# Two-layer hybrid trunk of state-space, pooling and squared-ReLU feed-forward blocks

A Trainium2 kernel in raw Bass, and a series of changes to it. Each change is traced through the code, then its result is given.

Every engine except SP runs a `Fori` over the two layers; SP streams weight blocks into two `raw` slots, which Act and Vector split into `whi` and `wlo`. PE forms each product from three operand pairs per K block into one of two PSUM tiles, and `tile_done` and `tile_free` pass those tiles between PE and their readers, 96 tiles a layer. Act makes squares, table functions and high parts, Vector makes low parts, scans and sums, and Pool makes rotation products and issues DMAs, several of them through the DRAM buffers `ua_dram`, `bt_dram`, `cy_dram` and `k_dram`. Semaphores are never reset, so the waits inside the layer loops name cumulative counts built from `l`. The class `Steps` numbers an engine's own dependent instructions, 112 a turn on Vector and 179 on Pool.

## The inputs

The reference program's inputs, by name, type and shape:

~~~text
x_prompt: float32 [1, 1024, 1024]
x_sample: float32 [1, 64, 1024]
state_ssm_re: float32 [2, 1, 32, 64]
state_ssm_im: float32 [2, 1, 32, 64]
state_pool: float32 [2, 1, 15, 512]
g_mix: float32 [2, 1024]
g_ffn: float32 [2, 1024]
w_in: float32 [2, 1024, 1024]
ssm_lambda_re: float32 [2, 32, 64]
ssm_lambda_im: float32 [2, 32, 64]
ssm_log_dt: float32 [2, 32]
ssm_b_re: float32 [2, 32, 64, 16]
ssm_b_im: float32 [2, 32, 64, 16]
ssm_c_re: float32 [2, 32, 16, 64]
ssm_c_im: float32 [2, 32, 16, 64]
ssm_d: float32 [2, 512]
w_glu: float32 [2, 512, 512]
w_pool: float32 [2, 4, 128, 128]
pool_scale: float32 [2, 512]
w_out: float32 [2, 1024, 1024]
w_ff1: float32 [2, 1024, 4096]
w_ff2: float32 [2, 4096, 1024]
g_final: float32 [1024]
~~~

## The kernel

This version passes the check below. Parts that the changes do not touch are left out, as marked.

~~~python
from contextlib import ExitStack
import numpy as np
import concourse.bass as bass
from concourse import mybir
F32 = mybir.dt.float32
F32R = mybir.dt.float32r
ALU = mybir.AluOpType
ACT = mybir.ActivationFunctionType
P = 128
DM = 1024
LAYERS = 2
SEQ, DSEQ = 1024, 64
BLK = 8
JP, JS = SEQ // BLK, DSEQ // BLK
J = JP + JS
T = BLK * J
KD = DM // P
KA = 4
DFF = 4 * DM
GROUPS, CH, ST = 32, 16, 64
GP = GROUPS // 2
EPS = 1e-5
CHUNKS = ((0, 3), (3, 6), (6, 8))
WIDE = 3 * J
B_WIN, B_WOB, B_GLU, B_WOA, B_FF = 0, 8, 12, 14, 18
FFC = DFF // P // KD
NB = B_FF + 2 * KD * FFC
T_WIN, T_POOL, T_WOB, T_GLU, T_WOA, T_FF = 0, 8, 12, 20, 24, 32
NT = T_FF + 2 * KD * FFC
S_SUM1, S_PREP, S_DRIVE, S_SUM2 = 0, 3, 19, 35
NS = 38
NM = 17
C_LRE, C_LIM, C_LDT = 0, 16, 32
C_M = 48
C_BRE = C_M + NM * GP
C_BIM, C_CRE, C_CIM = C_BRE + 256, C_BRE + 512, C_BRE + 768
C_ID = C_BRE + 1024
C_HIST = C_ID + 128
C_RC = C_HIST + 64
NPP = C_RC + 64
L_FFN, L_NEXT, L_SCALE, NLP = 0, 8, 16, 20
D_D, D_INIT, ND = 0, 32, 64
TWO_PI = 6.283185307179586
# ... lines 44 to 46 left out
MAGIC = 12582912.0
def hybrid_trunk(nc, x_in, w_blocks, w_pool, prep_in, gain0, layer_in, dstate_in,
                 y_out, pool_out, ssm_out):
    x_hist = nc.dram_tensor("x_kept", (LAYERS + 1, KD, P, T), F32, kind="Internal").ap()
    ua_dram = nc.dram_tensor("ua_dram", (KA * P, BLK, J), F32, kind="Internal").ap()
    ya_dram = nc.dram_tensor("ya_dram", (KA * P, BLK, J), F32, kind="Internal").ap()
    bt_dram = nc.dram_tensor("bt_dram", (P, GP, 2, P), F32, kind="Internal").ap()
    cy_dram = nc.dram_tensor("cy_dram", (P, GP, 2, P), F32, kind="Internal").ap()
    k_dram = nc.dram_tensor("k_dram", (CH, GROUPS, 240), F32, kind="Internal").ap()
    with ExitStack() as ctx:
        base = ((nc.sbuf_base + 31) // 32) * 32
        words = (nc.sbuf_usable_end - base) // 4
        def at(name, offset, shape, dt=F32):
            assert offset + int(np.prod(shape[1:])) <= words, name
            return nc.alloc_sbuf_tensor_at(name, list(shape), dt, offset=base + 4 * offset)
        def sem(name):
            return ctx.enter_context(nc.semaphore(name))
# ... lines 64 to 67 left out
        H = KD * T
# ... lines 69 to 80 left out
        G = 3 * H
# ... lines 82 to 109 left out
        pt = at("prep_products", o + 2176, [P, 2, 576])
        kst = at("k_stage", o + 3328, [CH, 4, P])
        R = G + 2 * H
        raw = at("w_raw", R, [P, 2, 1024])
        whi = at("w_high", R + 2048, [P, 2, 1024], F32R)
        wlo = at("w_low", R + 4096, [P, 2, 1024], F32R)
        A = R + 6144
# ... lines 117 to 124 left out
        S = A + 3264
# ... lines 126 to 131 left out
        ps = [ctx.enter_context(nc.psum_tensor(f"tile{i}", [P, 3, 512], F32)) for i in range(2)]
        sm = [ctx.enter_context(nc.psum_tensor(f"small{i}", [P, 512], F32)) for i in range(2)]
        raw_landed = [sem(f"raw_landed{i}") for i in range(2)]
        whi_made = sem("whi_made")
        wlo_made = sem("wlo_made")
        tile_done = sem("tile_done")
        tile_free = sem("tile_free")
        small_done = sem("small_done")
        small_free = sem("small_free")
# ... lines 141 to 157 left out
        pe_passed = sem("pe_passed")
        pool_passed = sem("pool_passed")
        x_quart = sem("x_quart")
        y_quart = sem("y_quart")
        bt_out = sem("bt_out")
        cy_out = sem("cy_out")
        k_out = sem("k_out")
        zero_set = sem("zero_set")
        k_zero = sem("k_zero")
        ua_out = sem("ua_out")
        ublk_in = sem("ublk_in")
        hist_made = sem("hist_made")
        hist_out_s = sem("hist_out_s")
        diff_made = sem("diff_made")
        wp_in = sem("wp_in")
# ... lines 173 to 182 left out
        st_p = sem("st_p")
        fin_made = sem("fin_made")
        fin_out = sem("fin_out")
        ya_out = [sem(f"ya_out{i}") for i in range(4)]
# ... lines 187 to 193 left out
        sq_v = sem("sq_v")
        ghi_made = sem("ghi_made")
        hid_made = sem("hid_made")
        y_made = sem("y_made")
        y_out_s = sem("y_out_s")
        def tile_of(t, m):
            return t[:, bass.ds(m, 1), :].rearrange("p a n -> p (a n)")
        def f32(ap):
            return ap.bitcast(F32)
        def halves(tile, flat, also=()):
            yield (tile[:, 0:2, 0:WIDE], flat[:, 0:2 * WIDE].rearrange("p (c n) -> p c n", c=2),
                   *(a[:, 0:2 * WIDE].rearrange("p (c n) -> p c n", c=2) for a in also))
            yield (tile[:, 2, 0:2 * J], flat[:, 2 * WIDE:T], *(a[:, 2 * WIDE:T] for a in also))
        class Steps:
            def __init__(self, eng, semaphore):
                self.eng, self.sem, self.base, self.n = eng, semaphore, 0, 0
            def __call__(self, ins):
                ins.then_inc(self.sem, 1)
                self.n += 1
            def wait(self):
                self.eng.wait_ge(self.sem, self.base + self.n)
            def enter(self, i, per_turn):
                self.saved = (self.base, self.n)
                self.base, self.n = self.base + self.n + i * per_turn, 0
            def leave(self, turns, per_turn):
                assert self.n == per_turn, (self.n, per_turn)
                self.base, self.n = self.saved[0], self.saved[1] + turns * per_turn
        def quarter(t, q, *rest):
            return t[(slice(None), slice(4 * q, 4 * q + 4), *rest)]
        def rotate(step, tensor_tensor, tmp, q, src, dst, shift, sign, told=None):
            for a, n in ((0, JP - shift), (JP, JS - shift)):
                cos, sin = (quarter(rot[:, i], q, slice(0, n)) for i in range(2))
                re, im = (quarter(src, q, i, slice(a, a + n)) for i in range(2))
                t0, t1 = (tmp[:, i, 0:4 * n].rearrange("p (g j) -> p g j", j=n) for i in range(2))
                for ri, (u, w_, op) in enumerate(((re, im, ALU.subtract if sign > 0 else ALU.add),
                                                  (im, re, ALU.add if sign > 0 else ALU.subtract))):
                    step.wait()
                    step(tensor_tensor(t0, cos, u, ALU.mult))
                    step(tensor_tensor(t1, sin, w_, ALU.mult))
                    step.wait()
                    ins = tensor_tensor(quarter(dst, q, ri, slice(a + shift, a + shift + n)), t0, t1, op)
                    if told is not None and a and ri:
                        ins.then_inc(told, 1)
                    else:
# ... lines 238 to 240 left out
        def _(sp):
            sp.dma_start(g0[:, :], gain0).then_inc(const_in, 16)
            for s in range(2):
                sp.dma_start(raw[:, s, :], w_blocks[s]).then_inc(raw_landed[s], 16)
            with sp.Fori(1, LAYERS * NB // 2 + 1) as i:
                for s in range(2):
                    b = 2 * i + s
                    sp.wait_ge(wlo_made, b - 1)
                    sp.dma_start(raw[:, s, :], w_blocks[bass.ds(b, 1)].rearrange("a p n -> (a p) n")).then_inc(raw_landed[s], 16)
            sp.wait_ge(raw_landed[0], 16 * (LAYERS * NB // 2 + 1))
            sp.wait_ge(raw_landed[1], 16 * (LAYERS * NB // 2 + 1))
        @block.tensor
        def _(pe):
            def product(tile, slot, half, n_k, xh, xl, ready=None):
                for k in range(n_k):
                    if ready:
                        ready(k)
                    for n, (wt, xt) in enumerate(((whi, xh), (whi, xl), (wlo, xh))):
                        lhs = wt[:, slot, (half * n_k + k) * P:(half * n_k + k + 1) * P]
                        for c, (a, b) in enumerate(CHUNKS):
                            last = pe.matmul(ps[tile][:, c, 0:(b - a) * J], lhs, xt[:, k, a * J:b * J],
                                             start=(k == 0 and n == 0), stop=(k == n_k - 1 and n == 2))
                last.then_inc(tile_done, 1)
            def tile_at(n):
                pe.wait_ge(tile_free, n + 1)
            def block_at(b):
                pe.wait_ge(wlo_made, b + 1)
            def small_at(n):
                pe.wait_ge(small_free, n + 1)
            def sum_part(s, c, first, phase_no):
                a, b = CHUNKS[c]
                small_at(first + s + c)
                pe.wait_ge(sq_added, 7 * phase_no + 7)
                pe.matmul(sm[(s + c) % 2][:, 0:(b - a) * J], ones[:, :], rms[:, a * J:b * J],
                          start=True, stop=True).then_inc(small_done, 1)
            pe.wait_ge(ones_set, 1)
            with pe.Fori(0, LAYERS) as l:
                LB, LT, LS = l * NB, l * NT, l * NS
                def prep(q):
# ... lines 280 to 289 left out
                    for gl in range(2):
                        small_at(LS + s + 2 + gl)
                        pe.sem_inc(pe_passed, 1)
                        rows = slice(ST * gl, ST * gl + ST)
                        for g in range(4):
# ... lines 295 to 299 left out
                for t in range(KD):
                    tile_at(LT + t)
                    block_at(LB + t)
                    def ready(k):
                        if t == 0:
                            pe.wait_ge(h_made, l * 16 + k + 1)
                        if t == 1 and k == 2:
                            sum_part(S_SUM1, 2, LS, 2 * l)
                    product(t % 2, t % 2, 0, KD, hhi, hlo, ready)
# ... lines 309 to 315 left out
                for i in range(KA):
# ... lines 317 to 319 left out
                    for c, (a, b) in enumerate(CHUNKS):
                        out = ps[i % 2][:, c, 0:(b - a) * J].rearrange("p (t j) -> p t j", j=J)
                        pe.matmul(out[:, :, 0:JP], wp[:, k, :], ub[:, k, a:b, 2:2 + JP], start=True, stop=True)
                        mm = pe.matmul(out[:, :, JP:J], wp[:, k, :], ub[:, k, a:b, JP + 4:J + 4],
                                       start=True, stop=True)
                    mm.then_inc(tile_done, 1)
                def half_blocks(b0, t0, i, xh, xl, ready):
                    block_at(LB + b0 + i)
                    for h in range(2):
                        tile_at(LT + t0 + 2 * i + h)
                        product(h, i % 2, h, KA, xh, xl, ready if i == 0 and h == 0 else None)
                for i in range(4):
                    half_blocks(B_WOB, T_WOB, i, ybh, ybl,
                                lambda k: pe.wait_ge(tile_free, LT + T_POOL + KA + 2))
                    if i == 0:
                        pe.wait_ge(bt_in, 16 * (l + 1))
# ... lines 336 to 368 left out
                def ff_tile(slot, n, xh, xl, ready=None):
                    tile_at(LT + T_FF + n)
                    block_at(LB + B_FF + n)
                    product(slot, slot, 0, KD, xh, xl, ready)
                def ff2(c, m, odd):
                    ff_tile(odd, 16 * c + 8 + m, ghi, glo,
                            None if odd else lambda k: pe.wait_ge(hid_made, l * 32 + 8 * c + k + 1))
                pe.wait_ge(carry_free, l * GP + GP)
                for m in range(KD):
                    def ready(k):
                        if m == 0:
                            pe.wait_ge(h_made, l * 16 + 8 + k + 1)
                        if m == 1 and k == 2:
                            sum_part(S_SUM2, 2, LS, 2 * l + 1)
                    ff_tile(m % 2, m, hhi, hlo, ready)
# ... lines 384 to 398 left out
        def _(act):
            act.sem_inc(small_free, 2)
            def split_hi(b, s):
                act.wait_ge(raw_landed[s], 16 * (b + 1))
                act.activation(whi[:, s, :], raw[:, s, :], ACT.Copy).then_inc(whi_made, 1)
            def finish(m, phase_no, gain, keep):
                if m > 2:
                    act.wait_ge(sq_added, 7 * phase_no + m - 2)
                dst = (tr, ts)[m % 2] if m else rms
                act.activation(dst[:, :], x[:, m, :], ACT.Square).then_inc(sq_made, 1)
                act.activation(hhi[:, m, :], x[:, m, :], ACT.Copy, scale=gain[:, m:m + 1]).then_inc(hhi_made, 1)
                if keep is not None:
                    act.dma_start(keep, x[:, m, :]).then_inc(x_kept, 16)
            def roots(s, first):
                for c, (a, b) in enumerate(CHUNKS):
                    act.wait_ge(small_done, first + s + c + 1)
                    act.activation(rms[:, a * J:b * J], sm[(s + c) % 2][:, 0:(b - a) * J], ACT.Sqrt,
                                   scale=1.0 / DM, bias=eps_col[:, :]).then_inc(small_free, 1)
            for m in range(KD):
                act.dma_start(x[:, m, :], x_in[m]).then_inc(x_in_s[m], 16)
            split_hi(0, 0)
            act.wait_ge(const_in, 16)
            for m in range(KD):
                act.wait_ge(x_in_s[m], 16)
                finish(m, 0, g0, x_hist[0, m])
            split_hi(0, 1)
            act.wait_ge(ones_set, 1)
            with act.Fori(0, LAYERS) as l:
                LB, LT, LS = l * NB, l * NT, l * NS
                def ahead(b, t):
                    act.wait_ge(tile_done, LT + t + 1)
                    split_hi(l * (NB // 2) + b // 2 + 1, b % 2)
                def prep(q):
                    s = S_PREP + 4 * q
                    for ri in range(2):
                        act.wait_ge(small_done, LS + s + ri + 1)
                        if ri == 0:
                            act.wait_ge(bt_out, 16 * (l * 4 + q))
                        act.activation(btst[:, :, ri, :], sm[(s + ri) % 2][:, :].rearrange("p (g n) -> p g n", n=P),
                                       ACT.Copy).then_inc(small_free, 1)
                    act.wait_ge(small_free, LS + s + 2 + 2)
                    act.dma_start(bt_dram[:, 4 * q:4 * q + 4, :, :], btst[:, :, :, :]).then_inc(bt_out, 16)
                    for hb in range(2):
                        act.wait_ge(small_done, LS + s + 2 + hb + 1)
                        act.wait_ge(k_out, 16 * (l * 8 + 2 * q + hb))
                        act.activation(kst[:, :, :], sm[(s + hb) % 2][0:CH, :].rearrange("p (g n) -> p g n", n=P),
                                       ACT.Copy).then_inc(small_free, 1)
                        act.wait_ge(small_free, LS + s + 2 + hb + 1 + 2)
                        act.dma_start(k_dram[:, 8 * q + hb:8 * q + 8:2, 112:240], kst[:, :, :]).then_inc(k_out, 16)
                roots(S_SUM1, LS)
                ahead(0, 0)
                act.wait_ge(pp_in, 16 * (l + 1))
                act.activation(pa_q[:, 0, :], pp[:, C_LDT:C_LDT + GP], ACT.Exp).then_inc(prep_a, 1)
                act.wait_ge(prep_v, l * 2 + 1)
                act.activation(pa_mag[:, :, :], pa_mag[:, :, :], ACT.Exp).then_inc(prep_a, 1)
                act.activation(pa_s[:, :, :], pa_r[:, :, :], ACT.Sin).then_inc(prep_a, 1)
                act.activation(pa_k[:, :, :], pa_r[:, :, :], ACT.Sin, scale=0.5).then_inc(prep_a, 1)
                for t in range(1, KD):
                    ahead(t, t)
                    q = {2: 0, 3: 1, 5: 2, 7: 3}.get(t)
                    if q is not None:
                        prep(q)
                act.wait_ge(bt_out, 64 * (l + 1))
                act.wait_ge(k_out, 128 * (l + 1))
                act.wait_ge(cy_out, 128 * (l + 1))
                act.wait_ge(diff_made, l * KA + KA)
                act.wait_ge(lp_in, 16 * (l + 1))
                for i in range(KA):
                    k = KA - 1 - i
                    act.wait_ge(tile_done, LT + T_POOL + i + 1)
                    for pt_, out in halves(ps[i % 2], ybh[:, k, :]):
                        ins = act.activation(out, pt_, ACT.Copy, scale=lp[:, L_SCALE + k:L_SCALE + k + 1])
# ... lines 471 to 480 left out
                for q in range(4):
                    act.wait_ge(carry_free, l * GP + 4 * q + 4)
                    for tau in range(BLK):
                        act.dma_start(ya_dram[q * P:(q + 1) * P, tau, :].rearrange("(g c) j -> c g j", c=CH),
                                      ublk[CH * tau:CH * tau + CH, 8 * q:8 * q + 8, :]).then_inc(ya_out[q], 16)
                act.wait_ge(fin_made, 4 * (l + 1))
                for q in range(4):
                    act.wait_ge(ya_out[q], 16 * BLK * (l + 1))
# ... lines 489 to 496 left out
                for m in range(KA):
                    act.wait_ge(tile_done, LT + T_GLU + m + 1)
                    for pt_, out in halves(ps[m % 2], (tr, ts)[m % 2][:, :]):
                        ins = act.activation(out, pt_, ACT.Sigmoid)
                    ins.then_inc(sig_made, 1)
                    if m % 2:
                        ahead(B_GLU + m // 2, T_GLU + m)
                    act.wait_ge(tile_free, LT + T_GLU + m + 1 + 2)
                    act.activation(yah[:, m, :], ya[:, m, :], ACT.Copy).then_inc(yah_made, 1)
                for m in range(KD):
                    act.wait_ge(tile_free, LT + T_WOA + m + 1 + 2)
                    finish(m, 2 * l + 1, lp[:, L_FFN:L_FFN + KD], None)
                    if m % 2:
                        ahead(B_WOA + m // 2, T_WOA + m)
                def hidden(n, c, out):
                    act.wait_ge(tile_free, LT + T_FF + 16 * c + n + 1 + 2)
                    act.activation(out, tr[:, :], ACT.Square).then_inc(ghi_made, 1)
                def ahead_ff(c, n, m2, odd):
                    act.wait_ge(tile_done, LT + T_FF + 16 * c + n + 2 * m2 + odd + 1)
                    split_hi(l * (NB // 2) + (B_FF + n) // 2 + 8 * c + m2 + 1, odd)
                roots(S_SUM2, LS)
# ... lines 518 to 529 left out
                for m in range(KD):
                    act.wait_ge(tile_free, LT + T_FF + 16 * (FFC - 1) + 8 + m + 1 + 2)
                    finish(m, 2 * l + 2, lp[:, L_NEXT:L_NEXT + KD], x_hist[bass.ds(l + 1, 1), m].rearrange("a p n -> (a p) n"))
                    ahead_ff(FFC - 1, 8, m // 2, m % 2)
# ... lines 534 to 538 left out
            act.wait_ge(x_kept, 16 * KD * (LAYERS + 1))
            act.wait_ge(hist_out_s, 16 * LAYERS)
            act.wait_ge(fin_out, 16 * LAYERS)
        @block.vector
        def _(v):
            step = Steps(v, dve)
            v.sem_inc(tile_free, 2)
            def split_lo(b, s):
                v.wait_ge(whi_made, b + 1)
                v.tensor_tensor(wlo[:, s, :], raw[:, s, :], f32(whi[:, s, :]), ALU.subtract).then_inc(wlo_made, 1)
            def low_h(m, n, gain):
                v.wait_ge(hhi_made, n + 1)
                v.scalar_tensor_tensor(hlo[:, m, :], x[:, m, :], gain[:, m:m + 1], f32(hhi[:, m, :]),
                                       ALU.mult, ALU.subtract).then_inc(h_made, 1)
            def inverse(s, first, n):
                for c, (a, b) in enumerate(CHUNKS):
                    v.wait_ge(small_free, first + s + c + 1 + 2)
                    v.reciprocal(rms[:, a * J:b * J], rms[:, a * J:b * J]).then_inc(rstd, 1)
                v.wait_ge(rstd, n + 3)
# ... lines 558 to 566 left out
            with v.Fori(0, LAYERS) as l:
                LB, LT = l * NB, l * NT
                step.enter(l, DVE_STEPS)
                def ahead(b):
                    split_lo(LB + b + 2, b % 2)
                def tt(out, a, b, op):
                    step(v.tensor_tensor(out, a, b, op))
                def ttw(out, a, b, op):
                    step.wait()
                    tt(out, a, b, op)
                def over(ap, n):
                    return ap.unsqueeze(1).broadcast_to([P, n, GP])
# ... lines 579 to 662 left out
                for t in range(KD):
                    v.wait_ge(tile_done, LT + t + 1)
                    if t < KA:
                        for pt_, out, r in halves(ps[t % 2], ua[:, t, :], (rms[:, :],)):
                            ins = v.tensor_tensor(out, pt_, r, ALU.mult)
                        ins.then_inc(tile_free, 1)
                    else:
                        k = KD - 1 - t
                        if t == KA:
                            v.wait_ge(x_kept, 16 * KD * (l + 1))
                            step(v.memset(ub[:, :, :, 0:2], 0.0))
                            step(v.tensor_copy(ub[:, :, :, JP + 2:JP + 4].rearrange("p k t j -> p (k t) j"),
                                               pp[:, C_HIST:C_HIST + 64].rearrange("p (a j) -> p a j", j=2)))
                            step(v.memset(s0[:, :, 0:1], 0.0))
                            step(v.memset(s1[:, :, 0:1], 0.0))
                        for ch, (a, b) in (((0, 2), (0, 6)), ((2, 3), (6, 8))):
                            nt = (b - a) // (ch[1] - ch[0])
                            src = ps[t % 2][:, ch[0]:ch[1], 0:nt * J].rearrange("p c (t j) -> p c t j", j=J)
                            r = rms[:, a * J:b * J].rearrange("p (c t j) -> p c t j", t=nt, j=J)
                            dst = ub[:, k, a:b, :].rearrange("p (c t) j -> p c t j", t=nt)
                            for f, g in ((slice(0, JP), slice(2, JP + 2)), (slice(JP, J), slice(JP + 4, J + 4))):
                                ins = v.tensor_tensor(dst[:, :, :, g], src[:, :, :, f], r[:, :, :, f], ALU.mult)
                        ins.then_inc(tile_free, 1)
                        v.wait_ge(tile_free, LT + t + 1 + 2)
                        if t == KA:
                            v.wait_ge(hist_out_s, 16 * l)
                        for n, e in ((0, JP), (1, J + 2)):
                            ins = v.tensor_copy(hist[:, k, :, n, :], ub[:, k, :, e:e + 2])
                        ins.then_inc(hist_made, 1)
                    ahead(t)
                    if t == 0:
                        prep()
                    if t >= KA:
                        pooled(KD - 1 - t)
                for i in range(KA):
                    k = KA - 1 - i
                    v.wait_ge(ybh_made, l * KA + i + 1)
                    for pt_, out, hi in halves(ps[i % 2], ybl[:, k, :], (f32(ybh[:, k, :]),)):
                        ins = v.scalar_tensor_tensor(out, pt_, lp[:, L_SCALE + k:L_SCALE + k + 1], hi,
                                                     ALU.mult, ALU.subtract)
                    ins.then_inc(tile_free, 1)
                def add_to_x(n, m, tile):
                    v.wait_ge(tile_done, LT + n + 1)
                    for pt_, xt in halves(ps[tile], x[:, m, :] if isinstance(m, int) else tile_of(x, m)):
                        ins = v.tensor_tensor(xt, pt_, xt, ALU.add)
                    ins.then_inc(tile_free, 1)
                def wob(m):
                    v.wait_ge(x_back[m], 16 * (l + 1))
                    add_to_x(T_WOB + m, m, m % 2)
                    if m % 2:
                        ahead(B_WOB + m // 2)
                def pre(q):
                    v.wait_ge(small_free, l * NS + S_DRIVE + 4 * q + 4 + 2)
                    rotate(step, v.tensor_tensor, dtmp, q, w, zh, 0, -1)
                def scan(q):
                    step.wait()
                    for g in range(4 * q, 4 * q + 4):
                        for ri in range(2):
                            v.tensor_tensor_scan(w[:, g, ri, 0:JP], rmag[:, g:g + 1].to_broadcast([P, JP]),
                                                      zh[:, g, ri, 0:JP], 0.0, ALU.mult, ALU.add)
                            ins = v.tensor_tensor_scan(w[:, g, ri, JP:J], rmag[:, g:g + 1].to_broadcast([P, JS]),
                                                      zh[:, g, ri, JP:J], dd[:, D_INIT + ri * GP + g:D_INIT + ri * GP + g + 1],
                                                       ALU.mult, ALU.add)
                    ins.then_inc(scan_v, 1)
                def post(q):
                    v.wait_ge(scan_v, l * 4 + q + 1)
                    rotate(step, v.tensor_tensor, dtmp, q, w, zh, 1, 1)
                    v.memset(quarter(zh, q, slice(None), slice(0, 1)), 0.0)
                    for ri in range(2):
                        ins = v.tensor_copy(quarter(zh, q, ri, slice(JP, JP + 1)),
                                            dd[:, D_INIT + ri * GP + 4 * q:D_INIT + ri * GP + 4 * q + 4].unsqueeze(2))
                    ins.then_inc(st_v, 1)
# ... lines 735 to 738 left out
                v.wait_ge(small_free, l * NS + S_SUM2 + 2)
                v.wait_ge(hist_out_s, 16 * (l + 1))
                wob(2)
                pre(0)
# ... lines 743 to 765 left out
                for m in range(KA):
                    v.wait_ge(sig_made, l * KA + m + 1)
                    v.tensor_tensor(ya[:, m, :], ya[:, m, :], (tr, ts)[m % 2][:, :], ALU.mult).then_inc(tile_free, 1)
                    if m % 2:
                        ahead(B_GLU + m // 2)
# ... lines 771 to 777 left out
                def hidden(n, c, m, s, hi, lo):
                    v.wait_ge(tile_done, LT + T_FF + n + 1)
                    for pt_, out, r in halves(ps[s], tr[:, :], (rms[:, :],)):
                        ins = v.scalar_tensor_tensor(out, pt_, 0.0, r, ALU.max, ALU.mult)
                    ins.then_inc(tile_free, 1)
                    v.wait_ge(tile_free, LT + T_FF + n + 1 + 2)
                    v.tensor_tensor(ts[:, :], tr[:, :], tr[:, :], ALU.mult).then_inc(sq_v, 1)
                    split_lo(LB + B_FF + n + 2, s)
                    v.wait_ge(sq_v, l * 32 + 8 * c + m + 1)
                    v.wait_ge(ghi_made, l * 32 + 8 * c + m + 1)
                    v.tensor_tensor(lo, ts[:, :], f32(hi), ALU.subtract).then_inc(hid_made, 1)
# ... lines 789 to 811 left out
                                       ALU.mult, ALU.mult).then_inc(y_made, 1)
        @block.gpsimd
        def _(pool):
            step = Steps(pool, pool_s)
            def add_squares(phase_no):
                for m in range(1, KD):
                    pool.wait_ge(sq_made, 8 * phase_no + m + 1)
                    if m > 1:
                        pool.wait_ge(sq_added, 7 * phase_no + m - 1)
                    pool.tensor_tensor(rms[:, :], rms[:, :], (tr, ts)[m % 2][:, :], ALU.add).then_inc(sq_added, 1)
            pool.wait_ge(zero_set, 1)
            pool.dma_start(k_dram[:, :, 0:112], zero[:, :].unsqueeze(1).broadcast_to([CH, GROUPS, 112])).then_inc(k_zero, 16)
            pool.wait_ge(k_zero, 16)
            add_squares(0)
            with pool.Fori(0, LAYERS) as l:
                step.enter(l, POOL_STEPS)
                def tt(out, a, b, op):
                    step(pool.tensor_tensor(out, a, b, op))
                def of(dram):
                    return dram[bass.ds(l, 1)].rearrange("a p n -> (a p) n")
                pool.wait_ge(tile_done, l * NT)
                pool.wait_ge(h_made, l * 16 + 8)
                pool.sem_inc(pool_passed, 1)
                pool.dma_start(pp[:, :], of(prep_in)).then_inc(pp_in, 16)
                pool.dma_start(lp[:, :], of(layer_in)).then_inc(lp_in, 16)
                pool.wait_ge(sq_added, 14 * l + 7)
                pool.sem_inc(pool_passed, 1)
                pool.dma_start(wp[:, :, :].rearrange("p k d -> p (k d)"), of(w_pool)).then_inc(wp_in, 16)
                pool.wait_ge(prep_v, l * 2 + 2)
                cr = pp[:, C_CRE:C_CRE + 256].rearrange("p (g c) -> p g c", c=CH)
                ci = pp[:, C_CIM:C_CIM + 256].rearrange("p (g c) -> p g c", c=CH)
                for q in range(4):
                    def powers(a, n):
                        return (t[:, a:a + n, 4 * q:4 * q + 4].rearrange("p m g -> p g m").unsqueeze(3)
                                .broadcast_to([P, 4, n, CH]) for t in (pwr, pwi))
                    def many(a, n):
                        return a[:, 4 * q:4 * q + 4, :].unsqueeze(2).broadcast_to([P, 4, n, CH])
                    def products(n):
                        return (pt[:, i, 0:4 * n * CH].rearrange("p (g m c) -> p g m c", m=n, c=CH)
                                for i in range(2))
                    if q:
# ... lines 853 to 876 left out
                    pool.tensor_tensor(yq[:, ri, :, :, :], t0, t1, ALU.subtract).then_inc(y_quart, 1)
                    pool.wait_ge(y_quart, l * 4 + q + 1)
                    pool.sem_inc(pool_passed, 1)
                    for ri in range(2):
                        pool.dma_start(cy_dram[:, 4 * q:4 * q + 4, ri, :],
                                       yq[:, ri, :, 1:BLK + 1, :].rearrange("p g m c -> p g (m c)")).then_inc(cy_out, 16)
                for t in range(KA):
                    pool.wait_ge(tile_free, l * NT + t + 1 + 2)
                    pool.sem_inc(pool_passed, 1)
                    pool.dma_start(ua_dram[t * P:(t + 1) * P].rearrange("a t j -> a (t j)"), ua[:, t, :]).then_inc(ua_out, 16)
                pool.wait_ge(ua_out, 64 * (l + 1))
                pool.sem_inc(pool_passed, 1)
                for tau in range(BLK):
                    pool.dma_start(ublk[CH * tau:CH * tau + CH, :, :],
                                   ua_dram[:, tau, :].rearrange("(g c) j -> c g j", c=CH)).then_inc(ublk_in, 16)
                pool.wait_ge(hist_made, l * KA + KA)
                pool.sem_inc(pool_passed, 1)
                pool.dma_start(of(pool_out), hist[:, :, :, :, :].rearrange("p k t n j -> p (k t n j)")).then_inc(hist_out_s, 16)
                pool.wait_ge(tile_done, l * NT + KD)
                pool.wait_ge(bt_out, 64 * (l + 1))
                pool.sem_inc(pool_passed, 1)
                pool.dma_start(bt[:, :, :, :], bt_dram).then_inc(bt_in, 16)
                pool.dma_start(dd[:, :], of(dstate_in)).then_inc(dd_in, 16)
                pool.wait_ge(cy_out, 128 * (l + 1))
                pool.sem_inc(pool_passed, 1)
                pool.dma_start(cy[:, :, :, :], cy_dram).then_inc(cy_in, 16)
                pool.wait_ge(k_out, 128 * (l + 1))
                pool.sem_inc(pool_passed, 1)
                for tau in range(BLK):
                    a = CH * (BLK - 1 - tau)
                    pool.dma_start(kin[CH * tau:CH * tau + CH, :, :], k_dram[:, :, a:a + P]).then_inc(kin_in, 16)
                pool.wait_ge(tile_free, l * NT + T_POOL + KA + 2)
                pool.sem_inc(pool_passed, 1)
                for m in range(KD):
                    pool.dma_start(x[:, m, :], x_hist[bass.ds(l, 1), m].rearrange("a p n -> (a p) n")).then_inc(x_back[m], 16)
                pool.wait_ge(hist_out_s, 16 * (l + 1))
                pool.sem_inc(pool_passed, 1)
                for i in range(2):
                    step(pool.tensor_copy(rot[:, i, :, 0:1], phase[:, i, :].unsqueeze(2)))
                n = 1
                while n < JP:
                    step.wait()
                    for a in range(0, GP, 8):
                        g = slice(a, a + 8)
                        t0, t1 = (ptmp[:, i, 0:8 * n].rearrange("p (g j) -> p g j", j=n) for i in range(2))
                        fr, fi = (rot[:, i, g, n - 1:n].broadcast_to([P, 8, n]) for i in range(2))
                        sr, si = (rot[:, i, g, 0:n] for i in range(2))
                        for ri, (u, w_, op) in enumerate(((sr, si, ALU.subtract), (si, sr, ALU.add))):
                            step.wait()
                            tt(t0, u, fr, ALU.mult)
                            tt(t1, w_, fi, ALU.mult)
                            step.wait()
                            if n < JP // 2 or a == 0 or ri == 0:
                                tt(rot[:, ri, g, n:2 * n], t0, t1, op)
                    n *= 2
                pool.tensor_tensor(rot[:, 1, g, JP // 2:JP], t0, t1, ALU.add).then_inc(rot_made, 1)
                pool.wait_ge(rot_made, l + 1)
                pool.wait_ge(small_free, l * NS + S_SUM2 + 2)
                for q in (2, 3):
                    rotate(step, pool.tensor_tensor, ptmp, q, w, zh, 0, -1, pre_p)
                    pool.wait_ge(pre_p, l * 2 + q - 1)
                for q in (2, 3):
                    pool.wait_ge(scan_v, l * 4 + q + 1)
                    rotate(step, pool.tensor_tensor, ptmp, q, w, zh, 1, 1)
                    pool.memset(quarter(zh, q, slice(None), slice(0, 1)), 0.0)
                    for ri in range(2):
                        ins = pool.tensor_copy(quarter(zh, q, ri, slice(JP, JP + 1)),
                                               dd[:, D_INIT + ri * GP + 4 * q:D_INIT + ri * GP + 4 * q + 4].unsqueeze(2))
                    ins.then_inc(st_p, 1)
                    pool.wait_ge(st_p, l * 2 + q - 1)
                for s, (i, j) in enumerate(((JP - 1, JP - 1), (JS - 1, J - 1))):
                    cos, sin = (rot[:, r, :, i:i + 1] for r in range(2))
                    re, im = (w[:, :, r, j:j + 1] for r in range(2))
                    t0, t1 = (ptmp[:, r, 0:GP].unsqueeze(2) for r in range(2))
                    for ri, (u, w_, op) in enumerate(((re, im, ALU.subtract), (im, re, ALU.add))):
                        pool.wait_ge(fin_made, 4 * l + 2 * s + ri)
                        tt(t0, cos, u, ALU.mult)
                        tt(t1, sin, w_, ALU.mult)
                        step.wait()
                        pool.tensor_tensor(fin[:, s, ri, :].unsqueeze(2), t0, t1, op).then_inc(fin_made, 1)
                pool.wait_ge(fin_made, 4 * (l + 1))
                pool.sem_inc(pool_passed, 1)
                pool.dma_start(of(ssm_out), fin[:, :, :, :].rearrange("p s r g -> p (s r g)")).then_inc(fin_out, 16)
                add_squares(2 * l + 1)
                add_squares(2 * l + 2)
                step.leave(LAYERS, POOL_STEPS)
DVE_STEPS = 112
POOL_STEPS = 179
def _frames(xp, xs):
    d = xp.shape[-1]
    a = np.concatenate([xp.reshape(JP, BLK, d), xs.reshape(JS, BLK, d)], axis=0)
    return np.ascontiguousarray(a.transpose(2, 1, 0)).reshape(d // P, P, T)
def _lhs(wt, k0, n_k, m):
    return wt[k0 * P:(k0 + n_k) * P, m * P:(m + 1) * P].reshape(n_k, P, P).transpose(1, 0, 2).reshape(P, n_k * P)
def _pairs(a):
    return np.moveaxis(a.reshape(GP, 2, ST, *a.shape[2:]), 0, 2).reshape(P, GP, *a.shape[2:])
def kernel(**inputs):
# ... lines 974 to 1001 left out
    for l in range(LAYERS):
# ... lines 1003 to 1015 left out
        dstate[l, :, D_D:D_D + GROUPS] = np.tile(d, (BLK, 1))
# ... lines 1017 to 1022 left out
    args = [nc.dram_tensor(n, v.shape, F32, kind="ExternalInput").ap() for n, v in arrays.items()]
    outs = {"y_t": (KD, P, T), "pool_t": (LAYERS, P, 128), "ssm_t": (LAYERS, P, 64)}
    args += [nc.dram_tensor(n, s, F32, kind="ExternalOutput").ap() for n, s in outs.items()]
# ... lines 1026 to 1036 left out
~~~

## The check

Each version is built for the chip and then run in the instruction-level simulator with its race detector on. The run must end, and the outputs must be finite and agree with the reference within bounds. A version can fail by a data race (a PSUM bank conflict among them), a semaphore race, a deadlock, NaN or inf, wrong values, a read of memory that it has not written, or a refusal by the build. The simulator fills memory that was never written with NaN and refuses most reads of bytes that still belong to an earlier tile.

## Change 1, to the kernel above

~~~diff
--- before.py
+++ after.py
@@ -211,7 +211,8 @@
                 ins.then_inc(self.sem, 1)
                 self.n += 1
             def wait(self):
-                self.eng.wait_ge(self.sem, self.base + self.n)
+                if self.n:
+                    self.eng.wait_ge(self.sem, self.base + self.n)
             def enter(self, i, per_turn):
                 self.saved = (self.base, self.n)
                 self.base, self.n = self.base + self.n + i * per_turn, 0
@@ -432,7 +433,7 @@
                     s = S_PREP + 4 * q
                     for ri in range(2):
                         act.wait_ge(small_done, LS + s + ri + 1)
-                        if ri == 0:
+                        if ri == 0 and q:
                             act.wait_ge(bt_out, 16 * (l * 4 + q))
                         act.activation(btst[:, :, ri, :], sm[(s + ri) % 2][:, :].rearrange("p (g n) -> p g n", n=P),
                                        ACT.Copy).then_inc(small_free, 1)
@@ -440,7 +441,8 @@
                     act.dma_start(bt_dram[:, 4 * q:4 * q + 4, :, :], btst[:, :, :, :]).then_inc(bt_out, 16)
                     for hb in range(2):
                         act.wait_ge(small_done, LS + s + 2 + hb + 1)
-                        act.wait_ge(k_out, 16 * (l * 8 + 2 * q + hb))
+                        if q or hb:
+                            act.wait_ge(k_out, 16 * (l * 8 + 2 * q + hb))
                         act.activation(kst[:, :, :], sm[(s + hb) % 2][0:CH, :].rearrange("p (g n) -> p g n", n=P),
                                        ACT.Copy).then_inc(small_free, 1)
                         act.wait_ge(small_free, LS + s + 2 + hb + 1 + 2)
@@ -684,8 +686,6 @@
                                 ins = v.tensor_tensor(dst[:, :, :, g], src[:, :, :, f], r[:, :, :, f], ALU.mult)
                         ins.then_inc(tile_free, 1)
                         v.wait_ge(tile_free, LT + t + 1 + 2)
-                        if t == KA:
-                            v.wait_ge(hist_out_s, 16 * l)
                         for n, e in ((0, JP), (1, J + 2)):
                             ins = v.tensor_copy(hist[:, k, :, n, :], ub[:, k, :, e:e + 2])
                         ins.then_inc(hist_made, 1)
@@ -829,7 +829,7 @@
                     step(pool.tensor_tensor(out, a, b, op))
                 def of(dram):
                     return dram[bass.ds(l, 1)].rearrange("a p n -> (a p) n")
-                pool.wait_ge(tile_done, l * NT)
+                pool.wait_ge(tile_free, l * NT + 2)
                 pool.wait_ge(h_made, l * 16 + 8)
                 pool.sem_inc(pool_passed, 1)
                 pool.dma_start(pp[:, :], of(prep_in)).then_inc(pp_in, 16)
@@ -949,7 +949,8 @@
                     re, im = (w[:, :, r, j:j + 1] for r in range(2))
                     t0, t1 = (ptmp[:, r, 0:GP].unsqueeze(2) for r in range(2))
                     for ri, (u, w_, op) in enumerate(((re, im, ALU.subtract), (im, re, ALU.add))):
-                        pool.wait_ge(fin_made, 4 * l + 2 * s + ri)
+                        if s or ri:
+                            pool.wait_ge(fin_made, 4 * l + 2 * s + ri)
                         tt(t0, cos, u, ALU.mult)
                         tt(t1, sin, w_, ALU.mult)
                         step.wait()
~~~

The change skips or removes waits on `step`, `bt_out`, `k_out`, `hist_out_s` and `fin_made` that name only counts from before the turn, and makes Pool wait on `tile_free` instead of `tile_done`. Two things are to be checked: whether `tile_free` at `l * NT + 2` with `h_made` covers every earlier reader of `pp` and `lp`, and whether other waits order the previous turn's steps wherever `Steps.wait` meets `n` of zero.

Vector raises `tile_free` by 2 once and then by 1 per consumed tile, 96 a turn, so `l * NT + 2` means that every earlier tile is finished and read. `h_made` grows by 16 a turn. At `l * 16 + 8` the last `low_h` of the turn before has read its `lp` gain, and its wait on `hhi_made` shows that Act's `finish` has read it too. Other readers on these two engines, such as the copy of `pp[:, C_HIST:C_HIST + 64]`, lie earlier on those queues, which are strict FIFO by the Trainium skill ("PSUM — Partial Sum Buffer"). PE's matmuls are over with the last tile, and Pool's own reads of `pp` lie before its waits on `y_quart`. Both buffers are free.

Pool's last `step.wait()` of a turn names `base + 179`, which is the next turn's `base`. Vector calls `prep()` behind `v.wait_ge(tile_done, LT + t + 1)`, and PE's tile 0 waited for that same `h_made`, raised behind the earlier turn's Vector steps. Both orders stand.

The remaining dropped counts were named one turn earlier by the same engine: `bt_out, 64 * (l + 1)`, `k_out, 128 * (l + 1)`, `hist_out_s, 16 * (l + 1)` and `fin_made, 4 * (l + 1)`.

Verdict: it passes the check.

Result: the version passed the check.

## Change 2, on top of change 1

~~~diff
--- before.py
+++ after.py
@@ -211,8 +211,7 @@
                 ins.then_inc(self.sem, 1)
                 self.n += 1
             def wait(self):
-                if self.n:
-                    self.eng.wait_ge(self.sem, self.base + self.n)
+                self.eng.wait_ge(self.sem, self.base + self.n)
             def enter(self, i, per_turn):
                 self.saved = (self.base, self.n)
                 self.base, self.n = self.base + self.n + i * per_turn, 0
@@ -686,6 +685,8 @@
                                 ins = v.tensor_tensor(dst[:, :, :, g], src[:, :, :, f], r[:, :, :, f], ALU.mult)
                         ins.then_inc(tile_free, 1)
                         v.wait_ge(tile_free, LT + t + 1 + 2)
+                        if t == KA:
+                            v.wait_ge(hist_out_s, 16 * l)
                         for n, e in ((0, JP), (1, J + 2)):
                             ins = v.tensor_copy(hist[:, k, :, n, :], ub[:, k, :, e:e + 2])
                         ins.then_inc(hist_made, 1)
@@ -829,7 +830,7 @@
                     step(pool.tensor_tensor(out, a, b, op))
                 def of(dram):
                     return dram[bass.ds(l, 1)].rearrange("a p n -> (a p) n")
-                pool.wait_ge(tile_free, l * NT + 2)
+                pool.wait_ge(tile_done, l * NT)
                 pool.wait_ge(h_made, l * 16 + 8)
                 pool.sem_inc(pool_passed, 1)
                 pool.dma_start(pp[:, :], of(prep_in)).then_inc(pp_in, 16)
~~~

The change makes `Steps.wait` unconditional again, restores the wait on `hist_out_s` before `hist` is written, and returns Pool's first wait of a turn from `tile_free` to `tile_done`. Two things are to be checked: whether each turn's steps reach the `base` that `Steps.wait` names when `n` is zero, and whether `tile_done` at `l * NT` with `h_made` covers every earlier reader of `pp` and `lp`.

`enter` sets `base` to the count before the loop plus `i * per_turn`, and `leave` asserts that the body made `per_turn` steps: `DVE_STEPS` is 112 and `POOL_STEPS` is 179. Each `step(...)` puts one increment on one instruction. A wait with `n` of zero thus names only steps from before the turn, all ahead of it on the same queue. Pool even passed that count already, at the `step.wait()` behind its last two `tt`. The count is reached without later work.

Pool ends each turn with `add_squares(2 * l + 2)`. Its last wait on `sq_made` is answered by Act's `finish` for `m` of 7, which waited for `tile_free` at `LT + 98`. Vector frees a tile only after that tile's `tile_done`, so the next turn's `l * NT` is already reached. `h_made` at `l * 16 + 8` adds the last `low_h` and, through `hhi_made`, the last `finish`, the final readers of `lp`. Vector's and Act's reads of `pp` precede these on their queues, which are strict FIFO by the Trainium skill ("PSUM — Partial Sum Buffer"), and Pool's own lie before its waits on `y_quart`.

The restored `16 * l` was named by `v.wait_ge(hist_out_s, 16 * (l + 1))` a turn earlier.

Verdict: it passes the check.

Result: the version passed the check.

## Change 3, on top of change 1

~~~diff
--- before.py
+++ after.py
@@ -441,8 +441,7 @@
                     act.dma_start(bt_dram[:, 4 * q:4 * q + 4, :, :], btst[:, :, :, :]).then_inc(bt_out, 16)
                     for hb in range(2):
                         act.wait_ge(small_done, LS + s + 2 + hb + 1)
-                        if q or hb:
-                            act.wait_ge(k_out, 16 * (l * 8 + 2 * q + hb))
+                        act.wait_ge(k_out, 16 * (l * 8 + 2 * q + hb))
                         act.activation(kst[:, :, :], sm[(s + hb) % 2][0:CH, :].rearrange("p (g n) -> p g n", n=P),
                                        ACT.Copy).then_inc(small_free, 1)
                         act.wait_ge(small_free, LS + s + 2 + hb + 1 + 2)
~~~

The change makes the wait on `k_out` before each write of `kst` unconditional, so the first half of the first quarter in each layer waits too. Two things are to be checked: whether `k_out` reaches `16 * (l * 8 + 2 * q + hb)` without needing work queued behind that wait, and whether every DMA that reads `kst` has finished before the next activation rewrites it.

Act issues eight DMAs from `kst` per turn, two for each of four `q`, and each adds 16 to `k_out`. The wait names `16 * (l * 8 + 2 * q + hb)`: eight for each finished turn and `2 * q + hb` of the current one, all issued ahead of it on Act's own queue. In the case that now waits, `q` and `hb` are 0 and the count is `128 * l`. That is 0 in the first turn, and in the second it is 128, which `act.wait_ge(k_out, 128 * (l + 1))` named in the first. Nothing behind the wait is needed.

`kst` is a single buffer. An activation fills it, `act.wait_ge(small_free, LS + s + 2 + hb + 1 + 2)` includes that activation's own increment, and then the DMA reads it. The next activation into `kst` waits for 16 times the number of DMAs issued from it so far. No later DMA has been issued that could supply part of this count, so every earlier one has given its full 16. All reads of `kst` are over when it is rewritten.

Verdict: it passes the check.

Result: the version passed the check.

## Change 4, to the kernel above

~~~diff
--- before.py
+++ after.py
@@ -444,7 +444,8 @@
                         act.activation(kst[:, :, :], sm[(s + hb) % 2][0:CH, :].rearrange("p (g n) -> p g n", n=P),
                                        ACT.Copy).then_inc(small_free, 1)
                         act.wait_ge(small_free, LS + s + 2 + hb + 1 + 2)
-                        act.dma_start(k_dram[:, 8 * q + hb:8 * q + 8:2, 112:240], kst[:, :, :]).then_inc(k_out, 16)
+                        g = 8 * q + 4 * hb
+                        act.dma_start(k_dram[:, g:g + 4, 112:240], kst[:, :, :]).then_inc(k_out, 16)
                 roots(S_SUM1, LS)
                 ahead(0, 0)
                 act.wait_ge(pp_in, 16 * (l + 1))
~~~

The change sends the four groups in `kst` to consecutive groups of `k_dram`, starting at `8 * q + 4 * hb`, instead of to every second group starting at `8 * q + hb`. Two things are to be checked: whether the eight DMAs of a layer write each group of `k_dram` exactly once, and whether the products PE forms from `rows` for each `gl` belong to the groups that `g:g + 4` names.

For `q` from 0 to 3 and `hb` of 0 or 1 the start `8 * q + 4 * hb` takes the values 0, 4, 8 up to 28, and each DMA covers four groups. The eight DMAs write each of the 32 positions once, and `k_out` receives the same counts. Coverage holds.

`_pairs` reshapes the group and state axes to `(GP, 2, ST)` and moves the pair index behind the state, so partitions 0 to 63 hold even groups and 64 to 127 hold odd ones. `rows = slice(ST * gl, ST * gl + ST)` picks one parity, and pair `4 * q + g` is group `8q + 2g + gl`. PE's `small_at(LS + s + 2 + gl)` meets Act's wait with `hb` equal to `gl`, so entry i of `kst` is group 8q + 2i + hb.

The DMA now stores it at 8q + 4hb + i. The two agree only for i = 3hb, the first and last of eight: position 1 receives group 2 and position 4 receives group 1. `kin` copies this order, so 24 of 32 groups apply another group's kernel, and `x`, layer 1 and `y_out` take wrong values.

Verdict: it gives wrong values.

Result: the version gave wrong values.

~~~text
output 0 (1, 1024, 1024): relative error 2.105e-02 (under 2e-2 is asked for); farthest at (0, 391, 880): 1.5696104764938354 for 1.183801293373108
output 1 (1, 64, 1024): relative error 2.107e-02 (under 2e-2 is asked for); farthest at (0, 31, 919): -3.197538375854492 for -3.5206875801086426
output 2 (2, 1, 32, 64): relative error 1.186e-02 (under 2e-2 is asked for); farthest at (1, 0, 6, 4): 0.07838336378335953 for 0.0721462070941925
output 3 (2, 1, 32, 64): relative error 1.179e-02 (under 2e-2 is asked for); farthest at (1, 0, 1, 16): 0.0005474109202623367 for -0.0032983380369842052
output 4 (2, 1, 15, 512): relative error 1.161e-02 (under 2e-2 is asked for); farthest at (1, 0, 14, 462): 0.37323835492134094 for 0.2840040326118469
[cut]
~~~
